# A change to a kernel

A Trainium2 kernel in raw Bass. Each change is traced through the code before it is run; then its result is given, and at the end why.

## The inputs

From the reference program:

~~~python
D_MODEL = 1024
BATCH = 1
SEQ = 512
DEPTH = 2
CHUNK = 64
GDN_HEADS = 8
GDN_DK = 128
GDN_DV = 128
GDN_CONV = 4
GDN_QK = GDN_HEADS * GDN_DK
GDN_V = GDN_HEADS * GDN_DV
GDN_IN = 2 * GDN_QK + 2 * GDN_V + 2 * GDN_HEADS
GDN_DT_MIN = 1e-3
GDN_DT_MAX = 1e-1
S5_GROUP = 16
S5_GROUPS = D_MODEL // S5_GROUP
S5_STATE = 64
S5_DT_MIN = 1e-3
S5_DT_MAX = 1e-1
D_FF = 11 * D_MODEL // 4
N_EXPERTS = 8
TOP_K = 2
D_FF_EXPERT = D_FF // 2
N_EVEN = (DEPTH + 1) // 2
N_ODD = DEPTH // 2
ALPHA = (2 * DEPTH) ** 0.25
BETA_INIT = (8 * DEPTH) ** -0.25
LN_EPS = 1e-5
NORM_EPS = 1e-6
HEAD_DIM = 64
A_HEADS = 6
A_NOPE = 64
A_ROPE = 32
A_V = 64
Q_LORA = 768
KV_LORA = 256
ROPE_THETA = 10000.0
B_HEADS = 6
DILATED_PATTERNS = ((128, 1), (512, 4), (2048, 16))
C_HEADS = 4
IDX_HEADS = 8
IDX_DIM = 64
TOPK_MAX = 256
Q_BLOCK = 128
A_WIDTH = A_HEADS * A_V
B_WIDTH = B_HEADS * HEAD_DIM
C_WIDTH = C_HEADS * HEAD_DIM
MIX_WIDTH = A_WIDTH + B_WIDTH + C_WIDTH
N_ALIBI = B_HEADS + C_HEADS
def setup_inputs(seed=0):
    out = dict(first_inputs(seed))
    for name, value in second_inputs(seed + 1).items():
        if name != "x":
            out[name + "_2"] = value
    return out
def setup_inputs(seed=0):
    import zlib
    import numpy as np
    out = dict(_drawn_inputs(seed))
    spreads = {}
    factors = {'gdn_norm_g': 6.693,
     's5_lam_re': 8.0,
     's5_lam_im': 3.652,
     's5_log_dt': 3.563,
     's5_b_re': 4.418,
     's5_b_im': 4.339,
     's5_c_re': 4.316,
     's5_c_im': 4.614,
     'moe_b_router': 8.0,
     'b_ada_2': 6.07,
     'q_norm_g_2': 8.0,
     'kv_norm_g_2': 8.0,
     'w_uk_2': 2.756}
    for name, (base, spread) in spreads.items():
        noise = np.random.default_rng([zlib.crc32(name.encode()), seed]).standard_normal(out[name].shape)
        drawn = base * np.exp(spread * noise) if base else spread * noise
        out[name] = jnp.asarray(drawn.astype(out[name].dtype))
    for name, factor in factors.items():
        out[name] = (out[name] * factor).astype(out[name].dtype)
    return out
~~~

## The kernel

This version passes the check below. Parts that the changes do not touch are left out, as marked.

~~~python
from contextlib import ExitStack
import numpy as np
import concourse.bass as bass
from concourse import mybir
F32 = mybir.dt.float32
F32R = mybir.dt.float32r
ALU = mybir.AluOpType
ACT = mybir.ActivationFunctionType
AX_X = mybir.AxisListType.X
P = 128
D = 1024
KD = D // P
S = 512
# ... lines 14 to 20 left out
CH = 128
NCH = S // CH
LEVELS = 7
HB = CH // 2
HG = 4
# ... lines 26 to 32 left out
class Weights:
    def __init__(self, ring, ring_r, loaded, used):
        self.ring, self.ring_r, self.loaded, self.used = ring, ring_r, loaded, used
        self.tiles, self.first, self.size, self.holds = [], {}, {}, {}
# ... lines 37 to 47 left out
        src, slot, _ = self.tiles[index]
# ... lines 49 to 51 left out
        src, slot, _ = self.tiles[self.first[stage] + i]
        return [r[:, slot, 0:src.shape[1] * src.shape[2]] for r in (self.ring, self.ring_r)]
    def arrived(self, eng, stage, i):
        _, slot, ready = self.tiles[self.first[stage] + i]
        eng.wait_ge(self.loaded[slot], ready)
# ... lines 57 to 64 left out
        src, slot, _ = self.tiles[index]
# ... lines 66 to 91 left out
        self.prog, self.name = prog, name
        self.loads, self.after = None, None
# ... lines 94 to 101 left out
    def counter(self, name):
        self.taken.append(self.free.pop(0))
        return self.taken[-1]
# ... lines 105 to 120 left out
        self.prog.dirty, self.prog.turn = self.taken, 1 - self.prog.turn
        return False
def linker(eng, sem):
    count = [0]
    def link(ins):
        count[0] += 1
        ins.then_inc(sem, 1)
        eng.wait_ge(sem, count[0])
    return link
def keep_busy(prog, bank, n):
    for _ in range(n):
# ... lines 132 to 137 left out
class SplitTiles:
    QUARTERS = 4
    def __init__(self, prog, st, name, hi, at=0):
        self.nc, self.W, self.name, self.hi, self.at = prog.nc, prog.weights, name, hi, at
        self.hi_done, self.lo_done = st.counter("hi_done"), st.counter("lo_done")
        self.size, self.awaited = self.W.size[name], 0
# ... lines 144 to 149 left out
    def split_hi(self, act, j, only=slice(None)):
        W = self.W
        if j >= self.size:
            return
        x, _ = W.flat(self.name, j)
# ... lines 155 to 157 left out
        for cs, _ in self.pieces(j)[only]:
            self.nc.scalar.activation(self.hi[:, j % 2, cs], x[:, cs], ACT.Copy).then_inc(self.hi_done, 1)
    def split_lo(self, dve, j, only=slice(None)):
# ... lines 161 to 163 left out
        for cs, n in self.pieces(j)[only]:
# ... lines 165 to 193 left out
def project(prog, name, srcs, groups, hi=None, meanwhile=()):
    nc, W, ps = prog.nc, prog.weights, prog.ps
    NB = 8
# ... lines 197 to 201 left out
        _, _, width, tok, rows, _, _ = groups[i]
        return ps[rows, i % NB, :] if tok is None else ps[:, i % NB, 0:width]
    with Stage(prog, name) as st:
# ... lines 205 to 207 left out
        tiles = SplitTiles(prog, st, name, hi) if hi is not None else None
# ... lines 209 to 211 left out
        def _(pe):
            held, w = None, None
            for i, (tile, c, width, tok, rows, _, _) in enumerate(groups):
# ... lines 215 to 223 left out
                if tiles:
                    for k in range(k_tiles):
                        tiles.quarter(pe, tile, k // 2)
                        wk = [x[:, k, c:c + width] for x in w]
                        if tok is None:
                            pair = wk, [x[:, k, :] for x in srcs]
                            out = ps[:, i % NB, :]
                        else:
                            pair = [x[:, k, tok * P:(tok + 1) * P] for x in srcs], wk
# ... lines 233 to 270 left out
    nc, ps, W = prog.nc, prog.ps, prog.weights
# ... lines 272 to 316 left out
def transpose_stage(prog, name, jobs, pool_side=None):
    nc, ps, ident = prog.nc, prog.ps, prog.ident
# ... lines 319 to 349 left out
def out_norm(prog, name, gb_src, gate=None, feature=None, last=False, early=None, into=None):
    nc, ps, W, acc, x_tok = prog.nc, prog.ps, prog.weights, prog.acc, prog.x_tok
# ... lines 352 to 360 left out
    with ExitStack() as own:
# ... lines 362 to 366 left out
        with Stage(prog, name) as st:
# ... lines 368 to 373 left out
            inverted, scaled, on_pool = st.counter("inverted"), st.counter("scaled"), st.counter("shifted")
# ... lines 375 to 464 left out
            def _(act):
# ... lines 466 to 472 left out
                def scale(t):
                    act.wait_ge(inverted, t + 1)
                    act.wait_ge(centred, t + 1)
                    nc.scalar.activation(acc[:, t, :], acc[:, t, :], ACT.Copy, scale=rs[:, t:t + 1]).then_inc(scaled, 1)
# ... lines 477 to 520 left out
            def _(pool):
# ... lines 522 to 524 left out
                for t in range(NT - 1):
                    pool.wait_ge(scaled, t + 1)
# ... lines 527 to 625 left out
class TurnedInput:
    def __init__(self, prog, st, l, bank):
        self.prog, self.nc, self.l, self.bank = prog, prog.nc, l, bank
        par = prog.ada_par[:, l, :]
        self.gamma, self.beta = par[:, 3 * KD:4 * KD], par[:, 4 * KD:5 * KD]
# ... lines 631 to 643 left out
    def move_act(self, act, t):
        act.wait_ge(self.turned, 2 * t + 1)
        for k in range(4):
            self.nc.scalar.activation(self.prog.x_feat[:, k, t * P:(t + 1) * P], self.bank(t, 0)[:, k, :], ACT.Identity,
                                      bias=self.beta[:, k:k + 1], scale=self.gamma[:, k:k + 1]).then_inc(self.act_moved, 1)
    def move_dve(self, dve, t):
        dve.wait_ge(self.turned, 2 * t + 2)
        for k in range(4, KD):
            self.nc.vector.tensor_scalar(self.prog.x_feat[:, k, t * P:(t + 1) * P], self.bank(t, 1)[:, k - 4, :],
                                         self.gamma[:, k:k + 1], self.beta[:, k:k + 1], ALU.mult, ALU.add).then_inc(self.dve_moved, 1)
    def high(self, act, t):
# ... lines 655 to 658 left out
    def low(self, dve, t):
# ... lines 660 to 663 left out
    def first_weights(self):
        raw, low = self.prog.weights.flat(f"index{self.l}", 0)
        return raw, low, self.prog.split_scratch[:, 0, 0:raw.shape[1]]
    def split_first_weights(self, dve, normed):
        dve.wait_ge(normed, 2)
        raw, low, high = self.first_weights()
        self.prog.weights.arrived(dve, f"index{self.l}", 0)
        self.nc.vector.tensor_copy(high, raw).then_inc(self.first_hi_done, 1)
        dve.wait_ge(self.first_hi_done, 1)
        self.nc.vector.tensor_tensor(low, raw, high.bitcast(F32), ALU.subtract).then_inc(self.first_hi_done, 1)
def norm_into_attention(prog, name, l):
    nc, ps, acc, x_tok = prog.nc, prog.ps, prog.acc, prog.x_tok
# ... lines 676 to 748 left out
def gdn_conv(prog, name, dests, taps, hi, conv, sq, sums, room, rows):
    nc, W, ps = prog.nc, prog.weights, prog.ps
    NF, PAD, NQK = len(dests), 3, 2 * HEADS
    SUM_BANK, ROW_BANK, BEHIND = 4, 5, 3
    with ExitStack() as own:
# ... lines 754 to 756 left out
        with Stage(prog, name) as st:
# ... lines 758 to 765 left out
            def _(pool):
                nc.gpsimd.memset(padded[:, :, 0:PAD], 0.0).then_inc(zeroed, 1)
                for f in range(NQK):
                    pool.wait_ge(activated, f + 1)
                    nc.gpsimd.tensor_tensor(sq[:, f % 2, :], dests[f], dests[f], ALU.mult).then_inc(squared, 1)
# ... lines 771 to 809 left out
            def _(act):
# ... lines 811 to 813 left out
                def round_square(f):
# ... lines 815 to 817 left out
                    nc.scalar.activation(sq_hi[:, f % 2, :], sq[:, f % 2, :], ACT.Copy).then_inc(sq_hi_done, 1)
# ... lines 819 to 864 left out
def gdn_z_gates(prog, name, hi, z, ba, params, sums, tabs, neg_a):
    nc, ps, W = prog.nc, prog.ps, prog.weights
    (g, beta, G, beG, kd, eL, t0, t1, ln_rk, G_less, beta_rk, eps_q) = tabs
# ... lines 868 to 871 left out
    BANKS, G_BANK, LAST_BANK = 6, 6, 7
# ... lines 873 to 877 left out
    with Stage(prog, name) as st:
# ... lines 879 to 881 left out
        tiles = SplitTiles(prog, st, name, hi)
# ... lines 883 to 905 left out
        def _(act):
# ... lines 907 to 922 left out
            nc.scalar.activation(beta, b, ACT.Sigmoid).then_inc(acted, 1)
            nc.scalar.activation(neg_a, a_log, ACT.Exp).then_inc(acted, 1)
            act.wait_ge(x_ready, 1)
            nc.scalar.activation(t1, t1, ACT.Exp, scale=-1.0).then_inc(acted, 1)
            act.wait_ge(acted, 3)
            nc.scalar.activation(t1, t1, ACT.Ln, bias=1.0).then_inc(acted, 1)
            nc.scalar.activation(ln_rk, sum_k, ACT.Ln, bias=prog.eps_norm).then_inc(acted, 1)
# ... lines 930 to 932 left out
            nc.scalar.activation(kd, kd, ACT.Exp).then_inc(acted, 1)
            nc.scalar.activation(eL, ps[:, LAST_BANK, 0:NCH * HEADS].rearrange("p (c h) -> p c h", h=HEADS), ACT.Exp
                                 ).then_inc(acted, 1)
            nc.scalar.activation(beG, beG, ACT.Exp).then_inc(acted, 1)
            nc.scalar.activation(beta_rk, ln_rk, ACT.Exp).then_inc(acted, 1)
# ... lines 938 to 940 left out
        def _(dve):
# ... lines 942 to 961 left out
            nc.vector.tensor_tensor(flat(kd), ps[:, LAST_BANK, 0:NCH * HEADS], flat(G_less), ALU.subtract).then_inc(diff, 1)
# ... lines 963 to 965 left out
class Decays:
    def __init__(self, prog, st, h0, q, k, g, G_less, ln_rk, dec, att, am, banks):
        self.prog, self.nc, self.ps, self.h0 = prog, prog.nc, prog.ps, h0
        self.q, self.k, self.g, self.G_less, self.ln_rk = q, k, g, G_less, ln_rk
        self.dec, self.att, self.am = dec, att, am
# ... lines 971 to 974 left out
        self.grown, self.scaled, self.weighted = st.counter("grown"), st.counter("scaled"), st.counter("weighted")
# ... lines 976 to 991 left out
        for banks, other in ((self.kk_banks, self.k), (self.qk_banks, self.q)):
# ... lines 993 to 1011 left out
        for at, r0, c0 in ((0, 0, 0), (0, HB, HB), (1, 0, HB)):
# ... lines 1013 to 1015 left out
    def grow(self, act, i):
        act.wait_ge(self.shifted, i + 1)
        self.nc.scalar.activation(self.dec[:, i, :], self.dec[:, i, :], ACT.Exp).then_inc(self.decayed, 1)
        if i >= 2:
            act.wait_ge(self.scaled, i - 1)
        self.nc.scalar.activation(self.eg[:, i % 2, :], self.g_bank(i), ACT.Exp).then_inc(self.grown, 1)
    def mask(self, pool, i):
        d, h = self.dec[:, i, :].rearrange("p (c n) -> p c n", n=P), self.h0 + i
        pool.wait_ge(self.decayed, i + 1)
        self.nc.gpsimd.tensor_tensor(d, d, self.prog.tri.unsqueeze(1).to_broadcast([P, NCH, P]), ALU.mult).then_inc(self.masked, 1)
        pool.wait_ge(self.grown, i + 1)
        pool.wait_ge(self.kq_product, i + 1)
        self.nc.gpsimd.tensor_tensor(self.q[:, h, :], self.q[:, h, :], self.eg[:, i % 2, :], ALU.mult).then_inc(self.scaled, 1)
class Turning:
    BANKS = (3, 7)
    def __init__(self, prog, st, k, v, k_tok, v_tok, beta):
        self.prog, self.nc, self.ps = prog, prog.nc, prog.ps
        self.jobs = [(x, t, hh) for t in range(NT) for hh in (0, HG) for x in range(2)]
        self.sources, self.outs, self.beta = (k, v), (k_tok, v_tok), beta
# ... lines 1035 to 1046 left out
        _, t, hh = self.jobs[j]
# ... lines 1048 to 1050 left out
        _, t, hh = self.jobs[j]
# ... lines 1052 to 1095 left out
class LateGate:
    def __init__(self, h0, ms, out, z):
        self.h0, self.ms, self.out, self.z = h0, ms, out, z
    def begin(self, st):
        self.rooted, self.inverted = st.counter("late_rooted"), st.counter("late_inverted")
    def root(self, nc):
        nc.scalar.activation(self.ms[:, NCH - 1, :], self.ms[:, NCH - 1, :], ACT.Sqrt).then_inc(self.rooted, 1)
    def invert(self, nc, dve):
        dve.wait_ge(self.rooted, 1)
        ms = self.ms.rearrange("p c h -> p (c h)")
        nc.vector.reciprocal(ms, ms).then_inc(self.inverted, 1)
        dve.wait_ge(self.inverted, 1)
    def gate(self, nc, c):
        for i in range(HG):
# ... lines 1110 to 1126 stand in the diff
    eye = prog.level_masks[:, DEEP, :]
    with Stage(prog, name) as st:
        cut, cleared = st.counter("cut"), st.counter("cleared")
# ... lines 1130 to 1148 stand in the diff
            def u(n):
                i = n % HG
                if n < 2:
                    pe.wait_ge(first_cut, n + 1)
                else:
                    pe.wait_ge(cut, n - 1)
                if n >= HG:
# ... lines 1156 to 1162 stand in the diff
                i = n % HG
# ... lines 1164 to 1175 stand in the diff
                for i in range(HG):
                    u(level * HG + i)
                for i in range(HG):
                    p(level * HG + i)
# ... lines 1180 to 1193 stand in the diff
                for c in range(NCH):
                    cs = slice(c * P, (c + 1) * P)
                    m = nc.tensor.matmul(ps[:, i, cs], inv_t[:, i, cs], v_tok[:, c, (h0 + i) * P:(h0 + i + 1) * P],
                                         start=True, stop=True)
                m.then_inc(v_ready, 1)
                for c in range(NCH):
                    cs = slice(c * P, (c + 1) * P)
                    m = nc.tensor.matmul(ps[:, HG + i, cs], kb[:, c, i * P:(i + 1) * P], inv_t[:, i, cs], start=True, stop=True)
                m.then_inc(w_ready, 1)
        @st.vector
        def _(dve):
            eyes = eye.unsqueeze(1).to_broadcast([P, NCH, HB])
            def scaled(n, rows):
                i = n % HG
# ... lines 1208 to 1214 stand in the diff
                cut_block(nc.vector, n).then_inc(first_cut, 1)
            if late:
                late.invert(nc, dve)
# ... lines 1218 to 1223 stand in the diff
                    n = level * HG + i
                    if level == 0:
                        dve.wait_ge(u_copied, n + 1)
                        nc.vector.tensor_tensor(blocks(pair[:, i, 0:W]), eyes, blocks(prod[:, i, 0:W]), ALU.subtract)
                        dve.wait_ge(p_ready, n + 1)
                        nc.vector.tensor_tensor(blocks(pair[:, i, W:2 * W]), eyes, blocks(ps[:, HG + i, W:2 * W]), ALU.subtract
                                                ).then_inc(updated, 1)
# ... lines 1231 to 1239 stand in the diff
            dve.wait_ge(corner_ready, HG)
            for i in range(HG):
                dve.wait_ge(v_ready, i + 1)
                nc.vector.tensor_copy(v_new[:, :, i * P:(i + 1) * P], ps[:, i, :].rearrange("p (c n) -> p c n", n=P))
        @st.scalar
        def _(act):
            def full(i, rows):
                return inv_t[rows, i, :].rearrange("p (c n) -> p c n", n=P)
            def scale_keys(dst, factor):
                for c in range(NCH):
                    for h in range(HG):
                        m = nc.scalar.activation(heads(dst[:, c])[:, h, :], heads(k_tok[:, c, hs])[:, h, :], ACT.Copy,
                                                 scale=factor[:, c, h0 + h:h0 + h + 1])
# ... lines 1253 to 1258 stand in the diff
                m = nc.scalar.activation(full(i, high)[:, :, low], nothing, ACT.Copy, scale=0.0)
            m.then_inc(cleared, 1)
            act.wait_ge(keyed, 1)
            scale_keys(k_tok[:, :, hs], kd)
            act.wait_ge(cleared, 1)
# ... lines 1264 to 1270 stand in the diff
                                     ).then_inc(placed, 1)
            for i in range(HG):
                act.wait_ge(w_ready, i + 1)
                nc.scalar.activation(w_t[:, i, :], ps[:, HG + i, :], ACT.Copy)
class Scan:
    def __init__(self, prog, st, h0, q, att, k_tok, eL, u, w_t, state, out, sq, ms, eps_q, z):
        self.nc, self.ps, self.h0 = prog.nc, prog.ps, h0
        self.q, self.att, self.k_tok, self.eL, self.u, self.w_t, self.state = q, att, k_tok, eL, u, w_t, state
        self.out, self.sq, self.ms, self.eps_q, self.z = out, sq, ms, eps_q, z
        self.ws, self.v_new, self.o_ready = st.counter("ws"), st.counter("v_new"), st.counter("o_ready")
        self.o_copied, self.kv, self.s_new = st.counter("o_copied"), st.counter("kv"), st.counter("s_new")
        self.squared, self.averaged, self.rooted = (st.counter(n) for n in ("squared", "averaged", "rooted"))
    def read_state(self, pe, c):
        pe.wait_ge(self.s_new, c)
        for i in range(HG):
            m = self.nc.tensor.matmul(self.ps[:, 0, i * P:(i + 1) * P], self.w_t[:, i, c * P:(c + 1) * P],
                                      self.state[:, c % 2, i * P:(i + 1) * P], start=True, stop=True)
        m.then_inc(self.ws, 1)
    def add_keys(self, pe, c):
        pe.wait_ge(self.v_new, c + 1)
        for i in range(HG):
            hp = slice(i * P, (i + 1) * P)
            m = self.nc.tensor.matmul(self.ps[:, 0, hp], self.k_tok[:, c, (self.h0 + i) * P:(self.h0 + i + 1) * P],
                                      self.u[:, c, hp], start=True, stop=True)
        m.then_inc(self.kv, 1)
    def outputs(self, pe, c, heads):
        nc, bank, cs = self.nc, self.ps[:, 1 + c % 2, :], slice(c * P, (c + 1) * P)
        pe.wait_ge(self.v_new, c + 1)
        if c >= 2:
            pe.wait_ge(self.o_copied, c - 1)
        for i in heads:
            hp = slice(i * P, (i + 1) * P)
            if c:
                nc.tensor.matmul(bank[:, hp], self.q[:, self.h0 + i, cs], self.state[:, c % 2, hp], start=True, stop=False)
            m = nc.tensor.matmul(bank[:, hp], self.att[:, i, cs], self.u[:, c, hp], start=(c == 0), stop=True)
        m.then_inc(self.o_ready, len(heads))
    def average(self, dve, link, c):
        dve.wait_ge(self.squared, c + 1)
        link(self.nc.vector.tensor_reduce(self.ms[:, c, :], self.sq[:, c % 2, :].rearrange("p (h n) -> p h n", n=P), AX_X, ALU.add))
# ... lines 1310 to 1319 left out
    def new_values(self, dve, c):
        if c == 0:
            dve.sem_inc(self.v_new, 1)
        else:
            dve.wait_ge(self.ws, c)
            self.nc.vector.tensor_tensor(self.u[:, c, :], self.u[:, c, :], self.ps[:, 0, :], ALU.subtract).then_inc(self.v_new, 1)
    def update(self, dve, c):
        nc, ps, state = self.nc, self.ps, self.state
# ... lines 1328 to 1342 left out
    def copy_out(self, act, c):
# ... lines 1344 to 1349 left out
        self.nc.scalar.activation(self.sq[:, c % 2, :], self.out[:, c, hs], ACT.Square).then_inc(self.squared, 1)
# ... lines 1351 to 1437 left out
                if c:
                    scan.root(act, c - 1)
            scan.root(act, LAST)
def gdn_layer(prog, inp):
    nc = prog.nc
    with ExitStack() as own:
        def new(name, shape, c=own):
            return prog.sbuf(name, shape, c)
        N_TABS = 12
# ... lines 1447 to 1453 stand in the diff
        masks = new("gdn_masks", [P, LEVELS * HB])
        prog.level_masks = masks[:, :].rearrange("p (l n) -> p l n", n=HB)
        with ExitStack() as mid:
            q, k, z = (new(n, s, mid) for n, s in (("gdn_q", [P, HEADS, S]), ("gdn_k", [P, HEADS, S]), ("gdn_z", [P, NT, D])))
            with ExitStack() as before:
                z_hi = hi_slots(prog, before, "gdn_z_hi")
            k_tok, v_tok = new("gdn_ktok", [P, NT, D], mid), new("gdn_vtok", [P, NT, D], mid)
            with ExitStack() as early:
# ... lines 1462 to 1465 left out
                first_stage(prog, inp, [(taps[:, :], inp["gdn_taps"]), (par[:, :], inp["gdn_par"]),
                                        (masks[:, :], inp["cst"][:, 3 * P:3 * P + LEVELS * HB])])
                gdn_conv(prog, "gdn_conv", [x[:, h, :] for x in (q, k, v) for h in range(HEADS)], taps,
                         prog.split_scratch, k_tok[:, 0, :].rearrange("p (b n) -> p b n", b=2),
                         v_tok[:, 0, :].rearrange("p (b n) -> p b n", b=2), sums[:, :],
                         z_hi.rearrange("p a n -> p (a n)")[:, D:], v_tok[0:2 * HEADS, 1, 0:S])
                gdn_z_gates(prog, "gdn_z", z_hi, z, ba, par, sums[:, :], tabs, neg_a)
                halves = [prog.x_free[:, i * HG:(i + 1) * HG, :] for i in range(2)]
                dec, att = (prog.x_feat[:, i * HG:(i + 1) * HG, :] for i in range(2))
                def gain(t):
                    x = z[:, t, :].rearrange("p (h n) -> p h n", n=P)
                    nc.gpsimd.tensor_tensor(x, x, norm_g.unsqueeze(1).to_broadcast([P, HEADS, P]), ALU.mult)
                gdn_decays(prog, "gdn_decays0", (0, q, k, g, G_less, ln_rk, dec, att, halves[0]), (k, v, k_tok, v_tok, beta), gain)
            late_dec, late_att = k[:, 0:HG, :], v_tok[:, :, 0:HG * P]
            inv, sq = new("gdn_inv", [P, HG, S], mid), new("gdn_sq", [P, 2, S], mid)
# ... lines 1481 to 1487 stand in the diff
            solve(HG, halves[1], halves[0], late_dec, LateGate(0, ms[:, 0], prog.acc, z))
            gdn_scan(prog, "gdn_scan4", (HG, q, late_att, k_tok, eL, late_dec, halves[1], state, prog.acc, sq, ms[:, 1], eps_q, z))
        out_norm(prog, "gdn_out", inp["ln_gb"][0], early=lambda sp: first_tiles(prog, sp, "gdn_out", inp))
GROUPS, GC, GP = 64, 16, 64
PAIRS = GROUPS // 2
STEP = P // GC
NJ = S // STEP
TWO_PI = 2 * np.pi
# ... lines 1496 to 1499 left out
SC = 4
# ... lines 1501 to 1521 left out
class Parameters:
# ... lines 1523 to 1528 left out
        self.prog, self.nc, self.inp, self.s5 = prog, prog.nc, inp, s5
# ... lines 1530 to 1539 left out
        self.row = room[:, 2 * n:2 * n + D]
        at = 2 * n + D
# ... lines 1542 to 1546 left out
        at, m = at + n, self.QUADS * STEP * GC
# ... lines 1548 to 1597 left out
    def scalar(self, act, c):
# ... lines 1599 to 1604 left out
        if c == 2:
            act.wait_ge(self.to_act, 1)
            act_on(t, xr, ACT.Tanh, scale=0.5).then_inc(self.acted, 1)
            act_on(mag, mag, ACT.Exp).then_inc(self.acted, 1)
            act.wait_ge(self.to_act, 2)
            act_on(half, xi, ACT.Sin, scale=0.5).then_inc(self.acted, 1)
# ... lines 1611 to 1624 left out
    def angles(self, dve):
# ... lines 1626 to 1636 left out
        tt(mag, xr.unsqueeze(1).to_broadcast(rep), tau, ALU.mult).then_inc(self.to_act, 1)
# ... lines 1638 to 1652 left out
        for part, table in enumerate((mag, cos, pow_im)):
# ... lines 1654 to 1735 left out
    return prog.nc.vector.scalar_tensor_tensor(out=weights, in0=weights, scalar=1.0, in1=row, op0=ALU.mult, op1=ALU.mult,
                                               accum_out=prog.mods[:, layer, n:n + 1])
def finish_conditions(prog, link, layer):
    nc, mods, scale = prog.nc, prog.mods[:, layer, :], prog.mods[:, layer, KD:2 * KD]
    par = prog.ada_par[:, layer, :]
    gamma, beta = par[:, 3 * KD:4 * KD], par[:, 4 * KD:5 * KD]
# ... lines 1742 to 1773 left out
GLU = "s5_glu"
# ... lines 1775 to 1787 left out
def s5_layer(prog, inp, s5):
    nc, ps, W, ident = prog.nc, prog.ps, prog.weights, prog.ident
# ... lines 1790 to 1803 left out
    with ExitStack() as own, Stage(prog, name) as st:
# ... lines 1805 to 1814 left out
        u_landed, q_landed, placed = ([st.counter(f"{n}_{b}") for b in range(SC)] for n in ("u_landed", "q_landed", "placed"))
        pool_placed = [st.pool_counter(f"pool_placed_{b}") for b in range(SC)]
        @st.tensor
        def _(pe):
# ... lines 1819 to 1865 left out
            def outputs(b):
                pe.wait_ge(placed[b], 16 * STEP)
# ... lines 1868 to 2020 left out
        def _(dve):
# ... lines 2022 to 2076 left out
            def turn_out(b):
                t, h = room.t, room.h[b % room.H_RING]
                cos, sin = angles(b)
                late, early = slice(1, NJ), slice(0, NJ - 1)
# ... lines 2081 to 2122 left out
            raw, low = W.flat(GLU, 0)
# ... lines 2124 to 2127 left out
            nc.vector.tensor_tensor(low, raw, first_gate_hi(prog).bitcast(F32), ALU.subtract).then_inc(gate_split, 1)
# ... lines 2129 to 2166 left out
        def _(sp):
# ... lines 2168 to 2174 left out
            def place(b):
                sp.wait_ge(zeroed, b + 1)
                sp.wait_ge(skip_added, 2 * b + 2)
                for i in range(STEP):
                    rows = LR * b
                    sp.dma_start(mix[b][i::STEP, :, 0, 0:(STEP - i) * GC], lag[rows:rows + GC, :, i * GC:]
                                 ).then_inc(placed[b], 16)
# ... lines 2182 to 2205 left out
SLOTS = 192
# ... lines 2207 to 2217 left out
        self.prog, self.parts, self.w = prog, parts, (w1, w3, w2)
# ... lines 2219 to 2299 left out
    W = prog.weights
# ... lines 2301 to 2307 left out
    W = prog.weights
# ... lines 2309 to 2325 left out
        self.prog, self.nc, self.ps, self.acc = prog, prog.nc, prog.ps, prog.acc
# ... lines 2327 to 2335 left out
        W = self.prog.weights
# ... lines 2337 to 2391 left out
def dense_parts(prog, st, buf, parts, w1, w3, w2, gates, beside=None, end=None):
    nc, ps = prog.nc, prog.ps
    x_hi, x_lo = prog.x_hi, prog.x_lo
    hid_hi, hid_lo, sig, prod, hi, lo = buf
# ... lines 2396 to 2406 left out
    def tensor(pe):
        if beside:
            keep_busy(prog, 7, 2)
        for e in parts_of(pe, parts, beside):
            for j in range(N_UP):
                c, which = divmod(j, 2)
# ... lines 2413 to 2575 left out
    def gpsimd(pool):
# ... lines 2577 to 2579 left out
        for e in parts_of(pool, parts, beside):
            for m in range(FT):
                pool.wait_ge(mult_done, e * FT + (m + 5))
                nc.gpsimd.tensor_tensor(hid_hi[:, m, :], prod[:, m % 2, :],
                                        prog.ones[:, 0:1].to_broadcast([P, S]), ALU.mult).then_inc(hi_ready, 1)
# ... lines 2585 to 2603 left out
def sparse_parts(prog, st, buf, w1, w3, w2, gates, place, chosen, table):
    nc, ps = prog.nc, prog.ps
    rows_in, y, moved, hid_hi, hid_lo, sig, prod, total, cross, hi, lo, pick, token, spot, home = buf
    homes = prog.x_free.rearrange("p k n -> p (k n)").rearrange("p (t n) -> p t n", n=D)
    both = prog.x_hi[:, :, 0:2 * SLOTS]
    xg = [both[:, :, part * SLOTS:(part + 1) * SLOTS] for part in range(2)]
    iota, token_id, first_row = table[:, 0:SLOTS], table[:, SLOTS:SLOTS + 2 * NT], table[:, SLOTS + 2 * NT:]
    LATE = SLOTS - P
    late, lower = slice(0, LATE), slice(LATE, P)
# ... lines 2613 to 2620 left out
     end_hi_done, end_lo_done, placed) = (
# ... lines 2622 to 2648 left out
    def tensor(pe):
# ... lines 2650 to 2676 left out
        def place_last():
            pe.wait_ge(placer_ready, 2)
            for t in range(NT):
# ... lines 2680 to 2693 left out
                m.then_inc(placed, 1)
        def expert(e, last):
            pe.wait_ge(x_hi_done, e * 3 + 3)
            pe.wait_ge(x_lo_done, e * 3 + 3)
            for j in range(N_UP):
                c, which = divmod(j, 2)
# ... lines 2700 to 2749 left out
    def scalar(act):
        def copy_cross(e, c, which):
            act.wait_ge(up_ready, e * N_UP + (2 * c + which + 1))
            act.wait_ge(halves_added, e * N_UP + (2 * c + which + 1))
            nc.scalar.activation(cross_of(c, which), half(c, which, 1), ACT.Copy).then_inc(cross_copied, 1)
# ... lines 2755 to 2796 left out
    def vector(dve):
# ... lines 2798 to 2802 left out
        def read_spots(n):
            dve.wait_ge(spot_ready, n)
            nc.vector.tensor_copy(spot[:, 0:1], ps[:, SPOT_BANK, 0:1])
            nc.vector.tensor_copy(spot[late, 1:2], ps[late, SPOT_BANK, 2:3]).then_inc(spot_read, 1)
# ... lines 2807 to 2811 left out
        def find_homes():
            pl, ch = place[:, :, 0:EXPERTS], chosen
            row, hit = (x[:, 0, 0:NT * EXPERTS].rearrange("p (t n) -> p t n", n=EXPERTS) for x in (total, cross))
            top, low, top_gate, low_gate = (prog.home_ends[:, i, :] for i in range(4))
# ... lines 2816 to 2827 left out
            nc.vector.tensor_scalar(home[:, 0, :], low, 1.0, None, ALU.subtract).then_inc(home_ready, 1)
# ... lines 2829 to 2841 left out
        def add_last():
# ... lines 2843 to 2846 left out
            for t in range(NT):
                dve.wait_ge(placed, t + 1)
# ... lines 2849 to 2961 left out
def dense_ffn(prog, name, w1, w3, w2, parts, inp, s5, gb_src):
    with ExitStack() as own:
# ... lines 2964 to 2966 left out
        gamma, beta = (x[:, :, :].rearrange("p a n -> p (a n)") for x in buf[2:4])
# ... lines 2968 to 2976 left out
def moe_experts(prog, name, w, gates, place, chosen, flag, table, gather):
# ... lines 2978 to 2980 left out
    with ExitStack() as own:
# ... lines 2982 to 2992 left out
        with Stage(prog, name) as st:
            sparse = sparse_parts(prog, st, buf, *w, gates, place, chosen, table)
            dense = dense_parts(prog, st, dense_buf, EXPERTS, *w, gates)
            def either(i):
                def program(eng):
                    if i == 4:
                        late = slice(0, SLOTS - P)
# ... lines 3000 to 3021 left out
def router(prog, inp, gates, place, left, flag, table, gather):
    nc, ps, W = prog.nc, prog.ps, prog.weights
    FILL, TAKEN = -3.0e38, -2.0e38
    with ExitStack() as own:
# ... lines 3026 to 3054 left out
        with Stage(prog, "s5_glu") as st:
# ... lines 3056 to 3069 left out
            late = slice(0, SLOTS - P)
# ... lines 3071 to 3352 left out
A_HEADS, A_NOPE, A_ROPE, A_V = 6, 64, 32, 64
Q_LORA, KV_LORA = 768, 256
B_HEADS, C_HEADS, HD = 6, 4, 64
IDX_HEADS, IDX_DIM = 8, 64
# ... lines 3357 to 3364 left out
def attention_constants():
# ... lines 3366 to 3380 left out
    blocks = P // A_ROPE
# ... lines 3382 to 3388 left out
    at = {n: list(range(a, b)) for n, a, b in zip(names, AT, AT[1:])}
# ... lines 3390 to 3419 left out
class Projection:
    PARTS = 4
    def __init__(self, prog, st, name, hi, srcs, groups, banks, pieces=1, at=0, size=None):
        self.at = at
        self.pieces = pieces
        self.nc, self.W, self.ps, self.name = prog.nc, prog.weights, prog.ps, name
        self.hi, self.srcs, self.groups, self.banks = hi, srcs, groups, banks
        self.size = size or self.W.size[name]
# ... lines 3428 to 3446 left out
        tanh, half, out, _ = self.groups[i][4]
# ... lines 3448 to 3456 left out
        x, _ = self.W.flat(self.name, self.at + j)
# ... lines 3458 to 3460 left out
        for cs, _ in self.cuts(j, x.shape[1], slice(None)):
            self.nc.scalar.activation(self.rounded(j, cs), x[:, cs], ACT.Copy).then_inc(self.hi_done, 1)
    def split_lo(self, dve, j, only=slice(None)):
# ... lines 3464 to 3466 left out
        for cs, n in self.cuts(j, x.shape[1], only):
# ... lines 3468 to 3475 left out
        cs = slice(h * half, (h + 1) * half)
# ... lines 3477 to 3494 left out
        _, _, width, tok, _, _ = self.groups[i]
        return self.ps[:, self.banks[i % len(self.banks)], 0:S if tok is None else width]
    def multiply(self, pe, i, ks, leave_at=0):
        _, c, width, tok, _, _ = self.groups[i]
        first_of_tile = i == 0 or self.groups[i - 1][0] != self.groups[i][0]
        tiles = self.tiles_of(self.groups[i])
        rows = KD // len(tiles)
# ... lines 3502 to 3508 left out
        for k in ks:
# ... lines 3510 to 3512 left out
            if tok is None:
                pair = w, [x[:, k, :] for x in self.srcs]
            else:
                pair = [x[:, k, tok * P:(tok + 1) * P] for x in self.srcs], w
# ... lines 3517 to 3521 left out
        i, at = divmod(p, self.PARTS)
# ... lines 3523 to 3534 left out
        for rows, cols, dst in self.groups[i][4]:
# ... lines 3536 to 3550 left out
        for rows, cols, dst in self.groups[i][4]:
# ... lines 3552 to 3556 left out
class Units:
    NS = 3
    def __init__(self, prog, st, heads, mem, o_banks, y, choice=None, reload=None):
        self.prog, self.nc, self.ps = prog, prog.nc, prog.ps
# ... lines 3561 to 3614 left out
        w, (scale, table, loaded, selected) = self.keys(u), self.heads[h][3:7]
# ... lines 3616 to 3646 left out
    def normalise(self, dve, link, u):
        x = self.s_sb[:, u % self.NS, 0:self.keys(u)]
        den, inv = self.small[:, u % 4, 2:3], self.small[:, u % 4, 3:4]
# ... lines 3650 to 3655 left out
        at, ts = self.heads[h][7], slice(t * P, (t + 1) * P)
        out = self.ps[:, self.o_bank(u), 0:P]
        if at in self.gated:
# ... lines 3659 to 3676 left out
        at, self.scores = NT * S, {}
# ... lines 3678 to 3693 left out
def attention_index(prog, name, l, groups, hi, qi, ki, wi, relu, causal, choice, loads, table_loads, gain, shift):
    nc, ps, mods = prog.nc, prog.ps, prog.mods
    units = [(t, i) for t in Selection.TILES for i in range(IDX_HEADS)]
    N, BANKS = len(units), 4
    with Stage(prog, name) as st:
        proj = Projection(prog, st, name, hi, (prog.x_lo, prog.x_hi), groups, (4, 5, 6, 7))
        scaled = st.counter("scaled")
# ... lines 3701 to 3704 left out
        before = by_token[-1] + 1
# ... lines 3706 to 3739 left out
        def _(act):
# ... lines 3741 to 3747 left out
            for n, (t, i) in enumerate(units):
# ... lines 3749 to 3751 left out
                nc.scalar.activation(relu[:, n % 2, 0:(t + 1) * P], ps[:, n % BANKS, 0:(t + 1) * P], ACT.Relu,
                                     scale=IDX_DIM ** -0.5).then_inc(relued, 1)
# ... lines 3754 to 3793 left out
    nc, ps = prog.nc, prog.ps
# ... lines 3795 to 3887 left out
    nc, ps, W = prog.nc, prog.ps, prog.weights
    rows, PER = slice(A_NOPE, A_DIM), P // A_ROPE
# ... lines 3890 to 4053 left out
    nc, ps, mods = prog.nc, prog.ps, prog.mods
# ... lines 4055 to 4121 left out
def attention_layer(prog, inp, l, last):
# ... lines 4123 to 4125 left out
    NB, NC_ = B_HEADS // 2, C_HEADS // 2
    with ExitStack() as own:
# ... lines 4128 to 4153 left out
        with ExitStack() as pair:
            qb, kb = (new(n, [P, NB, S], pair) for n in ("qb", "kb"))
            vb = new("vb", [P, NT, B_HEADS * HD], pair)
            with ExitStack() as early:
                qi, ki = new("qi", [P, IDX_HEADS // 2, S], early), new("ki", [P, S], early)
                wi, relu = new("wi", [P, NT, IDX_HEADS], early), new("relu", [P, 2, S], early)
                hi = early.enter_context(prog.nc.sbuf_tensor(f"index_hi{l}", [P, KD * UP_COLS], F32R))
# ... lines 4161 to 4180 left out
            with ExitStack() as early:
                hi = hi_slots(prog, early, f"dilated_hi{l}")
                hi = [hi[:, i, :] for i in range(2)]
                sq, rs = new("sq", [P, 2, S], early), new("rs", [P, 2, S], early)
# ... lines 4185 to 4219 left out
    prog.p_dram = prog.nc.dram_tensor("s5_p", (P, 2, PAIRS, GC, STEP), F32).ap()
    prog.q_dram = prog.nc.dram_tensor("s5_q", (P, 2, PAIRS, STEP + 1, GC), F32).ap()
    prog.mods = prog.sbuf("mods", [P, DEPTH, 3 * KD])[:, :, :]
    prog.ada_par = prog.sbuf("ada_par", [P, DEPTH, 5 * KD])[:, :, :]
# ... lines 4224 to 4227 left out
    prog.slot_table = inp["slot_table"]
    prog.x_rows = prog.nc.dram_tensor("x_rows", (S, D), F32).ap()
    prog.home_landed = [prog.ctx.enter_context(prog.nc.semaphore(f"home_landed_{t}")) for t in range(NT)]
# ... lines 4231 to 4356 left out
~~~

## The check

Each version is built for the chip and then run in the instruction-level simulator with its race detector on. The run must end, and the outputs must be finite and agree with the reference within bounds. A version can fail by a data race, a semaphore race, a deadlock, NaN or inf, wrong values, a read of memory that it has not written, or a refusal by the build. The simulator fills memory that was never written with NaN and refuses most reads of bytes that still belong to an earlier tile.

## Change 1, to the kernel above

~~~diff
--- before.py
+++ after.py
@@ -1110,17 +1110,30 @@
             hp = slice((self.h0 + i) * P, (self.h0 + i + 1) * P)
             nc.vector.scalar_tensor_tensor(out=self.out[:, c, hp], in0=self.out[:, c, hp], scalar=self.ms[:, c, i:i + 1],
                                            in1=self.z[:, c, hp], op0=ALU.mult, op1=ALU.mult)
-def gdn_inverse(prog, name, h0, beta, am, pair, inv_t, prod, part, k_tok, beG, kd, kb, v_tok, late):
+def gdn_inverse(prog, name, h0, beta, turned_beta, am, pair, inv_t, prod, part, k_tok, beG, kd, kb, v_tok, late):
     nc, ps = prog.nc, prog.ps
     DEEP = LEVELS - 1
     N = DEEP * HG
     W = NCH * HB
     low, high = slice(0, HB), slice(HB, P)
+    other = {0: high, HB: low}
     def blocks(x):
         return x.rearrange("p (c n) -> p c n", n=HB)
+    def of_bit(x, size, bit):
+        return x.rearrange("p (k b j) -> p b k j", b=2, j=size)[:, bit]
+    def changed(i, size):
+        x = pair[:, i, :]
+        return bass.AP(x.tensor, x.offset, [list(x.ap[0]), [W + size, 2], [2 * size, W // (2 * size)], [1, size]])
+    def product_of(which, i, rows, c):
+        at = which * W // 2 + c * HB // 2
+        return ps[rows, HG + i, at:at + HB // 2]
+    def products_of(i, size):
+        x = ps[:, HG + i, :]
+        return bass.AP(x.tensor, x.offset + 0, [list(x.ap[0]), [W // 2, 2], [size, W // (2 * size)], [1, size]])
     def cut_of(c):
         return slice(c * HB, (c + 1) * HB)
-    part = part[:, :, 0:W]
+    CUTS = 4
+    part = part.rearrange("p a (b n) -> p (a b) n", n=W)
     hs = slice(h0 * P, (h0 + HG) * P)
     def heads(x):
         return x.rearrange("p (h n) -> p h n", n=P)
@@ -1130,19 +1143,20 @@
         u_ready, u_copied = st.counter("u_ready"), st.counter("u_copied")
         p_ready, updated = st.counter("p_ready"), st.counter("updated")
         corner_ready, placed, keyed = st.counter("corner_ready"), st.counter("placed"), st.counter("keyed")
-        first_cut = st.counter("first_cut")
+        first_cut, beta_turned = st.counter("first_cut"), st.counter("beta_turned")
         v_ready, w_ready = st.counter("v_ready"), st.counter("w_ready")
         v_new, w_t = prod, am
         if late:
             late.begin(st)
         def cut_block(eng, n):
             level, i = divmod(n, HG)
-            return eng.tensor_tensor(blocks(part[:, n % 2, :]), blocks(am[:, i, 0:W]),
+            return eng.tensor_tensor(blocks(part[:, n % CUTS, :]), blocks(am[:, i, 0:W]),
                                      prog.level_masks[:, level, :].unsqueeze(1).to_broadcast([P, NCH, HB]), ALU.mult)
         @st.gpsimd
         def _(pool):
             for n in range(2, N):
-                pool.wait_ge(u_ready, n - 1)
+                if n >= CUTS:
+                    pool.wait_ge(u_ready, n - CUTS + 1)
                 cut_block(nc.gpsimd, n).then_inc(cut, 1)
         @st.tensor
         def _(pe):
@@ -1156,7 +1170,8 @@
                     pe.wait_ge(updated, n - HG + 1)
                 for c in range(NCH):
                     for rows in (low, high):
-                        m = nc.tensor.matmul(ps[rows, i, cut_of(c)], part[rows, n % 2, cut_of(c)],
+                        to = other[rows.start] if n >= HG else rows
+                        m = nc.tensor.matmul(ps[to, i, cut_of(c)], part[rows, n % CUTS, cut_of(c)],
                                              pair[rows, i, cut_of(c)] if n >= HG else eye[rows], start=True, stop=True)
                 m.then_inc(u_ready, 1)
             def p(n):
@@ -1164,12 +1179,17 @@
                 pe.wait_ge(u_copied, n + 1)
                 if n >= HG:
                     pe.wait_ge(updated, n - HG + 1)
+                size = 1 << (n // HG)
                 for c in range(NCH):
+                    if n < HG:
+                        for rows in (low, high):
+                            m = nc.tensor.matmul(ps[other[rows.start], HG + i, cut_of(NCH + c)], prod[rows, i, cut_of(c)], eye[rows],
+                                                 start=True, stop=True)
+                        continue
                     for rows in (low, high):
-                        x, t = prod[rows, i, cut_of(c)], pair[rows, i, cut_of(NCH + c)] if n >= HG else eye[rows]
-                        if n >= HG:
-                            nc.tensor.matmul(ps[rows, HG + i, cut_of(c)], t, x, start=True, stop=True)
-                        m = nc.tensor.matmul(ps[rows, HG + i, cut_of(NCH + c)], x, t, start=True, stop=True)
+                        x, t = prod[rows, i, cut_of(c)], pair[rows, i, cut_of(NCH + c)]
+                        nc.tensor.matmul(product_of(0, i, other[rows.start], c), t, of_bit(x, size, 0), start=True, stop=True)
+                        m = nc.tensor.matmul(product_of(1, i, rows, c), x, of_bit(t, size, 1), start=True, stop=True)
                 m.then_inc(p_ready, 1)
             keep_busy(prog, 2 * HG - 1, 2)
             for level in range(DEEP):
@@ -1180,14 +1200,14 @@
             for i in range(HG):
                 pe.wait_ge(updated, N - HG + i + 1)
                 for c in range(NCH):
-                    m = nc.tensor.matmul(ps[high, i, cut_of(c)], am[low, i, cut_of(NCH + c)], pair[low, i, cut_of(c)],
+                    m = nc.tensor.matmul(ps[low, i, cut_of(c)], am[low, i, cut_of(NCH + c)], pair[low, i, cut_of(c)],
                                          start=True, stop=True)
                 m.then_inc(u_ready, 1)
             for i in range(HG):
                 pe.wait_ge(u_copied, N + i + 1)
                 for c in range(NCH):
-                    m = nc.tensor.matmul(ps[low, HG + i, cut_of(c)], prod[high, i, cut_of(c)],
-                                         pair[high, i, cut_of(NCH + c)], start=True, stop=True)
+                    m = nc.tensor.matmul(ps[low, HG + i, cut_of(c)], prod[low, i, cut_of(c)],
+                                         pair[low, i, cut_of(NCH + c)], start=True, stop=True)
                 m.then_inc(corner_ready, 1)
             for i in range(HG):
                 pe.wait_ge(placed, 2 * HG + i + 1)
@@ -1208,7 +1228,8 @@
                 dve.wait_ge(u_ready, n + 1)
                 if n >= HG:
                     dve.wait_ge(p_ready, n - HG + 1)
-                scale = beta[rows, :, h0 + i:h0 + i + 1].to_broadcast([rows.stop - rows.start, NCH, HB])
+                scale = (turned_beta if n >= HG else beta)[rows, :, h0 + i:h0 + i + 1].to_broadcast(
+                    [rows.stop - rows.start, NCH, HB])
                 nc.vector.tensor_tensor(blocks(prod[rows, i, 0:W]), blocks(ps[rows, i, 0:W]), scale, ALU.mult
                                         ).then_inc(u_copied, 1)
             for n in range(2):
@@ -1218,6 +1239,8 @@
                 late.gate(nc, 0)
                 late.gate(nc, 1)
             for level in range(DEEP):
+                if level == 1 and not late:
+                    dve.wait_ge(beta_turned, 1)
                 for i in range(HG):
                     scaled(level * HG + i, slice(0, P))
                 for i in range(HG):
@@ -1231,9 +1254,10 @@
                         continue
                     dve.wait_ge(updated, n - HG + 1)
                     dve.wait_ge(p_ready, n + 1)
-                    nc.vector.tensor_tensor(pair[:, i, :], pair[:, i, :], ps[:, HG + i, :], ALU.subtract).then_inc(updated, 1)
+                    x = changed(i, 1 << level)
+                    nc.vector.tensor_tensor(x, x, products_of(i, 1 << level), ALU.subtract).then_inc(updated, 1)
             for i in range(HG):
-                scaled(N + i, high)
+                scaled(N + i, low)
             if late:
                 late.gate(nc, 2)
                 late.gate(nc, 3)
@@ -1253,6 +1277,9 @@
                 return m
             if late:
                 late.root(nc)
+            else:
+                nc.scalar.activation(turned_beta[low], beta[high], ACT.Copy)
+                nc.scalar.activation(turned_beta[high], beta[low], ACT.Copy).then_inc(beta_turned, 1)
             scale_keys(kb, beG).then_inc(keyed, 1)
             nothing = prog.ones[high, 0:1].unsqueeze(2).to_broadcast([HB, NCH, HB])
             for i in range(HG):
@@ -1264,7 +1291,8 @@
             for i in range(HG):
                 act.wait_ge(updated, N - HG + i + 1)
                 for rows in (low, high):
-                    nc.scalar.activation(full(i, rows)[:, :, rows], blocks(pair[rows, i, W:2 * W]), ACT.Copy).then_inc(placed, 1)
+                    nc.scalar.activation(full(i, rows)[:, :, rows], blocks(pair[other[rows.start], i, W:2 * W]), ACT.Copy
+                                         ).then_inc(placed, 1)
             for i in range(HG):
                 act.wait_ge(corner_ready, i + 1)
                 nc.scalar.activation(full(i, low)[:, :, high], blocks(ps[low, HG + i, 0:W]), ACT.Copy, scale=-1.0
@@ -1447,7 +1475,7 @@
         small = new("gdn_small", [P, N_TABS + 1, NCH * HEADS])
         tabs = [small[:, i, :].rearrange("p (c h) -> p c h", h=HEADS) for i in range(N_TABS)]
         neg_a = small[:, N_TABS, 0:HEADS]
-        g, beta, _, beG, kd, eL, _, _, ln_rk, G_less, beta_rk, eps_q = tabs
+        g, beta, _, beG, kd, eL, turned_beta, _, ln_rk, G_less, beta_rk, eps_q = tabs
         ms = new("gdn_ms", [P, 2, NCH, HG])
         par = new("gdn_par", [P, 16 + P])
         norm_g = par[:, 16:16 + P]
@@ -1481,7 +1509,7 @@
             state = inv[:, 0:2, :]
             def solve(h0, am, inv_t, prod, late=None):
                 kb = prog.acc[:, :, h0 * P:(h0 + HG) * P]
-                gdn_inverse(prog, f"gdn_inverse{h0}", h0, beta_rk, am, inv, inv_t, prod, sq, k_tok, beG, kd, kb, v_tok, late)
+                gdn_inverse(prog, f"gdn_inverse{h0}", h0, beta_rk, turned_beta, am, inv, inv_t, prod, sq, k_tok, beG, kd, kb, v_tok, late)
             solve(0, halves[0], halves[1], dec)
             gdn_scan_decays(prog, "gdn_scan0", (0, q, att, k_tok, eL, dec, halves[0], state, prog.acc, sq, ms[:, 0], eps_q, z),
                             (HG, q, k, g, G_less, ln_rk, late_dec, late_att, halves[1]))
~~~

### Trace

1. The hunks, in order.
- Signature: adds `turned_beta`, the map `other`, and the views `of_bit`, `changed`, `product_of`, `products_of`. `part` becomes [128, 4, 256] out of `sq` [128, 2, 512], `CUTS = 4`.
- Counters: adds `beta_turned`.
- `cut_block` and Pool: slot `n % 4`; the `u_ready` wait only for n >= 4.
- `u(n)`: output rows swapped for n >= 4.
- `p(n)`: level 0 writes swapped rows; later levels write 32-column products into banks 4 to 7.
- Corner matmuls: all on `low`.
- `scaled`: `turned_beta` for n >= 4.
- Vector: `beta_turned` wait at level 1; update through `changed`; `scaled(N + i, low)`.
- Scalar: two copies into `turned_beta`; placement reads `pair[other...]`.
- `gdn_layer`: `turned_beta` is table 6 (`t0` in `gdn_z_gates`).

Constants: HB = 64, W = 256, DEEP = 6, N = 24, HG = 4.

2. The `part` ring. Vector cuts n = 0, 1 into slots 0, 1. Pool cuts n = 2, 3 into slots 2, 3 with no wait; no earlier instruction of this stage touches those slots. n = 4 reuses slot 0 and waits `u_ready >= 1`, which is `u(0)`. n = 13 (slot 1) waits 10, which is `u(9)`, slot 1. n = 23 (slot 3) waits 20, which is `u(19)`, slot 3. The reader side keeps `cut >= n - 1`: n = 2 needs 1, n = 23 needs 22, and Pool makes 22 increments. The dropped waits for n = 2, 3 guarded slots 0, 1, which those cuts no longer write. The ordering against the previous stage's use of `sq` lies in `Stage`, whose lines are left out.

3. `turned_beta`. ScalarE copies [64, 4, 8] from partitions 64-127 to 0-63 and the reverse; source and destination are different tables, and the two writes cover disjoint partitions. The first reader is `scaled(4)`, behind `dve.wait_ge(beta_turned, 1)`. The increment sits on the second copy; the PSUM page of the Trainium skill calls the ScalarE queue strict FIFO and says engine-attached updates fire on completion. All 8 heads are copied, so the `late` call reads columns 4-7 written two stages earlier. Whether `gdn_scan_decays` touches table 6: `Scan` and `Decays` receive g, G_less, ln_rk, eL, eps_q, none of them table 6. In the `late` call the counter is taken but never incremented or awaited. `self.free.pop(0)` is called once more; the size of `free` is left out.

4. Shapes of the new views. `of_bit(x, size, 0)` on [64, 64] gives [64, 32/size, size], 32 columns; size runs 2 to 32. `product_of(0, i, rows, c)` covers columns 32c to 32c+32, `which = 1` covers 128+32c onward; the last ends at 256, inside the bank. `changed` is [2, W/(2·size), size]; its largest offset is (256 + size) + (256 − 2·size) + size − 1 = 511, inside the 512-wide `pair[:, i, :]`. `products_of` reads offsets 0 to 255, all written by the 16 matmuls of `p(n)`. Both strides, 256 + size and 128, are below a row, so no step crosses a row. Element (k, j) of chunk c sits at product column 32c + k·size + j and `pair` column 64c + 2k·size + j, plus size in the second half; the two patterns match.

5. Values, per 64-block. Level 0: `u` on unswapped rows, scaled by `beta`, gives X = βA-cut in `prod[rows]`. First half: M = I − X on own rows. `p` writes Xᵀ to the other rows, so the second half holds T = Mᵀ on swapped rows. Level >= 1: `u` computes cutᵀ·M from own rows into swapped rows; scaling by `turned_beta` gives each row its own block's factor. In `p`, `x` and `t` on `rows` both belong to the block of `other`. `product_of(0, other)` = Tᵀx = M·x lands on the block's own rows, where the first half lives; `product_of(1, rows)` = xᵀT lands on swapped rows, where the second half lives. Suspicion: are the dropped columns nonzero? The corner code puts the off-diagonal of T at `full(i, low)[:, :, high]`, so T is upper and M lower triangular. The level update of M is nonzero only in lower-left sub-blocks, columns with bit 0; that of T only in columns with bit 1. The views pick those. The mask contents are left out.

6. Corner. `ps[low, i]` = amᵀ·M_low has rows indexed by high tokens; `turned_beta[low]` = `beta[high]` scales them; `pair[low, second half]` is T of the high block. Placement reads the swapped half for each diagonal block. All three agree with the old arithmetic.

7. Cross-engine PSUM ordering, bank 4+i. `p(n)` waits `updated >= n - 3` before overwriting; the update waits `p_ready >= n + 1`. At level 0 the Vector read of columns 256-512 finds both halves written. Bank i: `scaled(n)` reads after `u_ready >= n + 1`; `u(n + 4)` waits `updated >= n + 1`, issued after `scaled(n)` on Vector. The corner `u` writes `ps[low, i]` after `updated >= 21 + i`. The corner `p` writes `ps[low, 4+i]` after `u_copied >= 25 + i`, which follows the last updates. `prod[low]` is rewritten after `p_ready >= 21 + i`. These close.

8. TensorE against itself. The PSUM page of the Trainium skill warns that two TensorE writes from different row tiles of one tiling mode into one bank × quadrant collide, and that software must keep them apart. The row tile follows the operands' start partition. In the old code `low` operands wrote only `ps[low]` and `high` operands only `ps[high]` within a call. In `u(n)` and level 0 of `p`, the swap keeps the split: row tile low writes quadrants 2-3, row tile high writes 0-1. Now `p(4)`, bank 4, c = 0:
- rows = low: `product_of(0, i, high, 0)`, partitions 64-127, columns 0-32.
- rows = low: `product_of(1, i, low, 0)`, partitions 0-63, columns 128-160.
- rows = high: `product_of(0, i, low, 0)`, partitions 0-63, columns 0-32.
- rows = high: `product_of(1, i, high, 0)`, partitions 64-127, columns 128-160.
The second and third matmuls are neighbours, from row tiles 0 and 64, both 64×64 tiles, both into bank 4, quadrants 0-1, 32 columns each. No semaphore wait stands between them; the only increment is on the last matmul. Matmuls on different row groups run concurrently per the TensorE page of the Trainium skill. The pattern repeats for every c, and the fourth matmul meets the first of c + 1 in quadrants 2-3. This is an unordered bank conflict between row tiles.

9. Accumulation bits. Every matmul has `start=True, stop=True`, so clearing a bank's bits loses no open group, and data of earlier columns stays readable.

10. Weighing. Ring counts, bounds, the table handoff and the algebra close. The fault that stays is step 8: it sits in the instruction stream on every schedule and is first met at `p(4)` of `gdn_inverse0`. Lesser risks are the extra counter and the partition-shifted ScalarE copies, neither shown to fail by the printed lines. Whether the detector models the row-tile rule is not shown; if it does not, the values would come out right. The forecast is a PSUM bank conflict.

Verdict before the run: it fails with a data race (chance of passing: 38 in 100).

### Result

The version failed with a data race.

~~~text
PsumBankConflict: PSUM bank conflict (core 0): PE WRITE(ps) and the earlier PE WRITE(ps) both use PSUM bank 4, partitions 0-31, and nothing orders them: the earlier instruction is PE instruction #1253 and engine PE is only synchronized with PE instructions through #1227. PSUM collision: two Tensor Engine matmuls from different row tiles (stationary operands at SBUF partitions 0 and 64, tiling mode 64x64) write the same PSUM bank quadrant (partitions 0-63 and 0-63) without ordering. The PE array runs different row tiles of one tiling mode concurrently; on trn2 this is NRT error 1004 (PSUM_COLLISION) at 4 or more fp32 columns per matmul and silently wrong sums at 1-2 columns.
Prior Instruction I-2431 :  PE Matmult out=[dt.float32@ps_set+2176:[[4096, 64], [1, 32]]] in=[dt.float32@gdn_inv_set+258:[[2048, 64], [4, 16], [1, 2]], dt.float32@x_feat_set:[[4096, 64], [1, 64]]] start_tensor_calc=True stop_tensor_calc=True tile_size=(64, 64) tile_position=(0, 0) 
Current Instruction I-2432 :  PE Matmult out=[dt.float32@ps_set+2048:[[4096, 64], [1, 32]]] in=[dt.float32@x_feat_set+262144:[[4096, 64], [4, 16], [1, 2]], dt.float32@gdn_inv_set+131328:[[2048, 64], [1, 64]]] start_tensor_calc=True stop_tensor_calc=True tile_size=(64, 64) tile_position=(64, 0) 
~~~

## Trying a fix

Step 8 found this: I-2431 is its second matmul (`ps_set+2176`, row tile 0), I-2432 its third (`ps_set+2048`, row tile 64), both in bank 4, partitions 0-63. Product 0 swaps rows, product 1 does not, so each needs its own bank; bank `i` already has product 0's split.

~~~diff
--- before.py
+++ after.py
@@ -1126,9 +1126,9 @@
         return bass.AP(x.tensor, x.offset, [list(x.ap[0]), [W + size, 2], [2 * size, W // (2 * size)], [1, size]])
     def product_of(which, i, rows, c):
-        at = which * W // 2 + c * HB // 2
-        return ps[rows, HG + i, at:at + HB // 2]
+        at = c * HB // 2
+        return ps[rows, which * HG + i, at:at + HB // 2]
     def products_of(i, size):
-        x = ps[:, HG + i, :]
-        return bass.AP(x.tensor, x.offset + 0, [list(x.ap[0]), [W // 2, 2], [size, W // (2 * size)], [1, size]])
+        x = ps[:, i, :]
+        return bass.AP(x.tensor, x.offset, [list(x.ap[0]), [HG * S, 2], [size, W // (2 * size)], [1, size]])
     def cut_of(c):
         return slice(c * HB, (c + 1) * HB)
~~~

Each quadrant of a bank now meets one row tile per call. Product 0 overwrites bank `i` only after `u_copied >= n + 1`, and `u(n + 4)` waits for `updated >= n + 1`, so its reads are over. The update reads banks `i` and `HG + i` with a step of 2048 elements, the bank distance. The main risks are a detector that treats this pattern as covering the banks between, and a value error that the first stop hid. Chance of passing: 85 in 100.

The patched version passed the check.

The run confirms that the race is gone and that the simulator accepts the update's read of banks `i` and `HG + i`; the patched version was not run on a chip. The patch cures the fault: it adds no wait and takes back no part of the change, since `u(n + 4)` already waited for `updated >= n + 1`. The detector did not object to the two-bank pattern, and no hidden value error showed.

## Why change 1 failed

The rule that decides the case is in the PSUM page of the Trainium skill: different row tiles of one tiling mode must not write one bank × quadrant unordered, even at disjoint columns. Before the change both products of `p(n)` wrote `ps[rows, HG + i, ...]`, so each quadrant had one row tile. By that page, 32 columns per matmul would raise error 1004 on a chip (not run).

The trace in hindsight. Step 8 decided it and named the reported pair, banks and columns. Its sentence "`low` operands wrote only `ps[low]`" is true only if its words "within a call" mean a call of `u` or `p`: the old corner matmuls wrote `ps[high, i, ...]` from `low` operands and `ps[low, HG + i, ...]` from `high` operands. The sentence after it is too broad for `u(n)`: the swap starts at n = 4, and for n < 4 row tile low still writes quadrants 0-1, so the split holds there as well.

The doubt in step 10 is settled: the detector models row tiles. The patched version keeps the lesser risks, the extra counter and the partition-shifted copies, and the algebra of steps 5 and 6, and it passed, which clears the counter, and the copies and the algebra in the simulator only. Steps 2, 3 and 5 rested on left-out lines: `Stage`, the size of `free`, the masks.

To carry over. When a change moves the operands or the output of row-tiled matmuls, list for each PSUM bank and quadrant the operand start partitions of the matmuls that nothing orders. A wait on TensorE orders an earlier matmul before a later one only if passing it implies, directly or through another engine, that the earlier one has completed. Two different row tiles of one tiling mode in one entry can collide, even at disjoint columns.
